# A change to a kernel

A Trainium2 kernel in raw Bass for eight cores. Each change is traced through the code before it is run; then its result is given, and at the end why.

## The inputs

From the reference program:

~~~python
D_MODEL = 2048
BATCH = 16
SEQ = 2048
DEPTH = 1
PLE_DIM = 256
GLA_HEADS = 4
GLA_DK = D_MODEL // 16
GLA_DV = D_MODEL // 8
GLA_RANK = 16
GLA_TAU = 16.0
GLA_CHUNK = 64
SWA_Q_HEADS = 16
SWA_KV_HEADS = 4
SWA_HEAD_DIM = D_MODEL // 32
WINDOW = 128
D_FF = 4 * D_MODEL
EPS = 1e-6
NEG = -1e30
BRANCH_A_WIDTH = GLA_HEADS * GLA_DV
BRANCH_B_WIDTH = SWA_Q_HEADS * SWA_HEAD_DIM
SPLIT_SIZES = [
    GLA_HEADS * GLA_DK,
    GLA_HEADS * GLA_DK,
    GLA_HEADS * GLA_DV,
    GLA_HEADS * GLA_DV,
    GLA_RANK,
    SWA_Q_HEADS * SWA_HEAD_DIM,
    SWA_KV_HEADS * SWA_HEAD_DIM,
    SWA_KV_HEADS * SWA_HEAD_DIM,
    D_MODEL,
    D_MODEL,
]
IN_WIDTH = sum(SPLIT_SIZES)
SPLITS = [int(s) for s in np.cumsum(SPLIT_SIZES)[:-1]]
kernel_name = "hybrid_gla_swa_sink_alibi_block"
def setup_inputs(seed: int = 0) -> dict:
    key = jax.random.key(seed)
    ks = jax.random.split(key, 20)
    f32 = jnp.float32
    def nrm(k, shape, scale):
        return jax.random.normal(k, shape, f32) * scale
    def gain(k, shape):
        return 1.0 + 0.05 * jax.random.normal(k, shape, f32)
    return {
        "x": nrm(ks[0], (BATCH, SEQ, D_MODEL), 1.0),
        "p": nrm(ks[1], (DEPTH, BATCH, SEQ, PLE_DIM), 1.0),
        "norm_mix": gain(ks[2], (DEPTH, D_MODEL)),
        "w_in": nrm(ks[3], (DEPTH, D_MODEL, IN_WIDTH), D_MODEL ** -0.5),
        "w_decay": nrm(ks[4], (DEPTH, GLA_RANK, GLA_HEADS * GLA_DK), GLA_RANK ** -0.5),
        "b_decay": nrm(ks[5], (DEPTH, GLA_HEADS * GLA_DK), 0.1),
        "gla_norm": gain(ks[6], (DEPTH, GLA_DV)),
        "attn_sinks": nrm(ks[7], (DEPTH, SWA_Q_HEADS), 0.5),
        "w_branch_a": nrm(ks[8], (DEPTH, BRANCH_A_WIDTH, D_MODEL), BRANCH_A_WIDTH ** -0.5),
        "w_branch_b": nrm(ks[9], (DEPTH, BRANCH_B_WIDTH, D_MODEL), BRANCH_B_WIDTH ** -0.5),
        "w_out": nrm(ks[10], (DEPTH, D_MODEL, D_MODEL), D_MODEL ** -0.5),
        "norm_mlp": gain(ks[11], (DEPTH, D_MODEL)),
        "w_up": nrm(ks[12], (DEPTH, D_MODEL, D_FF), D_MODEL ** -0.5),
        "w_down": nrm(ks[13], (DEPTH, D_FF, D_MODEL), D_FF ** -0.5),
        "norm_ple": gain(ks[14], (DEPTH, D_MODEL)),
        "w_ple_gate": nrm(ks[15], (DEPTH, D_MODEL, D_MODEL), D_MODEL ** -0.5),
        "w_ple_proj": nrm(ks[16], (DEPTH, PLE_DIM, D_MODEL), PLE_DIM ** -0.5),
        "norm_final": gain(ks[17], (D_MODEL,)),
    }
~~~

## The kernel

This version passes the check below. Parts that the changes do not touch are left out, as marked.

~~~python
import numpy as np
import concourse.bass as bass
import concourse.mybir as mybir
from concourse.bass_utils import run_bass_kernel_spmd
from collections import namedtuple
F32 = mybir.dt.float32
I32 = mybir.dt.int32
BF16 = mybir.dt.bfloat16
AF = mybir.ActivationFunctionType
ALU = mybir.AluOpType
AX = mybir.AxisListType
D = 2048
T = 512
EPS = 1e-6
N_CORES = 8
SLOPES = [2.0 ** (-8.0 * (h + 1) / 16.0) for h in range(16)]
C_GAIN, C_SINK, C_GN, C_TRI, C_DIST, C_ID, C_END = 0, 64, 80, 336, 464, 720, 848
A_QT, A_KT, A_VT, A_G2 = 0, 4096, 8192, 16384
A_YAT, A_YBT = 24576, 32768
A_PB0, A_PTB0, A_T = 40960, 45056, 49152
A_ACT, A_ASUM, A_XB = 0, 16384, 36864
A_Y, A_Z, A_US = 55296, 59392, 63488
A_ACT1, A_H0, A_R0 = 16384, 32768, 65536
A_X1, A_X1B = 40960, 24576
A_END = 67584
PIECE = 1024
NSTG = 4
SLAB = 4608
SLAB7 = 7168
PAIR_SLAB = 9216
PIECE7 = 1792
RING1 = 26880
RING0 = RING1 - NSTG * PIECE * 2
CONV_SHARE = (0.04, 0.2, 0.38, 0.38)
NLD = 8
W_OF = {2: 0, 5: 256, 6: 512, 7: 768, 1: 1024, 3: 1280, 4: 1536}
Step = namedtuple("Step", "kind t a banks tmp slab first last n")
class Values:
    def __init__(self, nc, counted):
        self.nc = nc
        self.counted = counted
        self.value = {}
        self.count = {}
        self.sems = {}
    def sem(self, name):
        if name not in self.sems:
            self.sems[name] = self.nc.alloc_semaphore(name)
        return self.sems[name]
    def up(self, name, *keys, by=1):
        self.count[name] = self.count.get(name, 0) + by
        for k in keys:
            assert k not in self.value, k
            self.value[k] = (name, self.count[name])
        return self.sem(name), by
    def at(self, *key):
        if self.counted is None:
            return self.sem("pe_dense"), 1
        name, n = self.counted[key]
        return self.sem(name), n
def slab_plan():
    plan = []
    def simple(name, w, c0, kc=16, ncols=256, r0=0):
        plan.append((name, [(w, r0, kc, c0, ncols, 0, ncols)]))
# ... lines 64 to 97 left out
def slab_len(pcs):
    return max(off - off % rl + kc * rl for (_, _, kc, _, _, off, rl) in pcs)
def is_mlp(name):
    return name[:2] in ("up", "dn")
# ... lines 102 to 114 left out
def quadrants(base):
    return ((base, 1, 0), (base + 256, 0, 0), (base + 512, 1, 1), (base + 768, 0, 1))
# ... lines 117 to 134 left out
def cast_engine(name, p):
    if is_mlp(name):
        return ("pool", "act", "pool", "act")[p]
    if name[:2] in ("wo", "pg"):
        return ("pool", "act", "pool", "act", "act")[p]
    return ("pool", "pool", "act", "pool", "pool")[p]
def sum_engine(p):
    return ("dve", "pool", "dve", "dve")[p]
class Order:
    def __init__(self, nt, tps):
# ... lines 145 to 151 left out
        self.seven = [mlp[i] and i // self.ns > 1 for i in range(nt * self.ns)]
        self.pair = [mlp[i] and i // self.ns == 1 for i in range(nt * self.ns)]
        self.lens = [PAIR_SLAB if self.pair[i] else SLAB7 if self.seven[i] else slab_len(self.plan[i % self.ns][1])
                     for i in range(nt * self.ns)]
        self.staged = [i // self.ns <= self.conv[i % self.ns] for i in range(nt * self.ns)]
        self.wb = [i // self.ns == self.conv[i % self.ns] and i // self.ns + 1 < nt for i in range(nt * self.ns)]
        self.items = []
        self.sp_items = []
# ... lines 160 to 179 left out
    def put(self, time, kind, t, *a, d=0, ab=0, tmp=0, slab=None, first=False, last=False):
        self.items.append((time, (kind, t, a, d, ab, tmp, slab, first, last)))
    def sp(self, time, kind, *a):
        self.sp_items.append((time, (kind,) + a))
    def is7(self, t, name):
        return self.seven[t * self.ns + self.sid[name]]
    def squares(self, s):
        kind, a = s.kind, s.a
# ... lines 188 to 200 left out
    def square_order(self):
        self.turn, turns = {}, []
        for s in self.steps:
            for which, k in self.squares(s):
                if k > 0:
                    n = len(turns)
                    self.turn[s.t, which, k] = (n % 2, turns[n - 2] if n >= 2 else None)
                    turns.append((s.t, which, k))
    def first_use(self):
        seen = set()
        self.opens = set()
        for s in self.steps:
            if s.kind in ("up", "dn", "ub", "db"):
                q = 0 if s.kind in ("up", "ub") else s.a[0]
                k = (s.kind, s.t, q)
                if k not in seen:
                    seen.add(k)
                    self.opens.add((s.kind, s.t) + s.a)
    def group(self, kind, t, *a, dur=3.46, slab=None, of=None, first=False, last=False, ab=0, tmp=0):
        i = None if slab is None else (t if of is None else of) * self.ns + self.sid[slab]
        if first:
            self.slab_start[i] = self.clock
        self.clock += dur
        self.put(self.clock, kind, t, *a, d=1, ab=ab, tmp=tmp, slab=i, first=first, last=last)
        return self.clock
    def mixer(self, t):
        t0 = self.clock
        put = self.put
# ... lines 229 to 328 left out
        put = self.put
# ... lines 330 to 344 left out
        put = self.put
# ... lines 346 to 358 left out
                put(e + (2.6 if j < 7 else 1.6), "um", t, q, j)
                put(e + 3.15, "asum", t, q, j)
            if q == 3:
                d0 = self.clock
            for j in range(8):
                b, e = self.block("db", t, q, j, slab="dn%d_%d" % (q, j))
                put(b + 1.8, "dy", t, q, j)
                put(b + 3.6, "dz", t, q, j)
                put(e + 0.1, "dx", t, q, j)
        if nxt:
            n = t + 1
            for i in range(2):
                self.sp(m0 + 4.0 + i, "xb", n, i)
                self.sp(m0 + 64.0 + 16.0 * i, "xb", n, 2 + i)
                self.sp(d0 + 32.0 + 20.0 * i, "xb", n, 4 + i)
            for k in range(8):
                put(m0 + 30.0 + 5.0 * k, "nsq", n, k)
                put(m0 + 100.0 + 5.0 * k, "nsq", n, 8 + k)
            put(m0 + 159.0, "rms", n, "mix", ab=1)
            for k in range(8):
                put(d0 + 3.0 + 4.0 * k, "na", n, 8 + k)
                put(d0 + 66.0 + 4.0 * k, "na", n, k)
    def gated(self, t):
        put = self.put
        p0 = self.clock
        put(p0 + 7.81, "rms", t, "ple", ab=1)
        for j in range(8):
            for c in range(2):
                f = 2 * j + c
                e = self.group("pg", t, f, dur=3.9, slab="pg%d" % j, first=c == 0, last=c == 1, ab=1, tmp=1)
                put(max(e + 0.02, p0 + 7.82 + 0.01 * f), "pge", t, f)
        put(self.clock + 0.1, "pgl", t)
    def pair_gated(self):
        put = self.put
        p0 = self.clock
        put(p0 + 3.91, "rms", 0, "ple", ab=1)
        put(p0 + 11.6, "rms", 1, "ple", ab=1)
        for n in range(4):
            self.sp(p0 + 1.0 + 8.0 * n, "xb", 2, n)
        for k in range(16):
            put(p0 + 22.0 + 4.2 * k, "nsq", 2, k)
        put(p0 + 95.0, "rms", 2, "mix", ab=1)
        for n in range(18):
            if n == 8:
                n0 = self.clock
            for t in range(2):
                j = n - 2 * t
                for c in range(2):
                    if 0 <= j < 8:
                        e = self.group("pg", t, 2 * j + c, dur=3.9, slab="pg%d" % j, of=1, first=c + t == 0,
                                       last=c + t == 2, ab=1, tmp=1)
                        put(e + 0.02, "pge", t, 2 * j + c)
            if n == 7:
                e0 = self.clock
                put(e0 - 7.7, "pgl", 0)
                put(e0 + 10.0, "rms", 0, "fin", ab=1)
        put(self.clock + 0.1, "pgl", 1)
        for n, k in enumerate((8, 9, 10, 11, 12, 13, 14, 15, 0, 1, 2, 3, 4, 5, 6, 7)):
            put(n0 + 1.0 + 0.85 * n, "na", 2, k)
    def block(self, kind, t, *a, slab, tmp=0):
        i = t * self.ns + self.sid[slab]
        self.slab_start[i] = b = self.clock
        self.clock += 6.13
        self.put(b + 0.01, kind, t, *a, d=4, tmp=tmp, slab=i, first=True, last=True)
        return b, self.clock
    def tail(self):
        t = self.nt - 1
        self.put(self.end + 1.0, "rms", t, "fin", ab=1)
        for n, k in enumerate((8, 9, 10, 11, 12, 13, 14, 15, 0, 1, 2, 3, 4, 5, 6, 7)):
            self.put(self.end + 2.0 + n, "fn", t, k)
        for n, g in enumerate((2, 3, 0, 1)):
            self.sp(self.end + 100.0 + n, "out", t, g)
    def loads(self):
        self.piece = {}
        self.pieces = []
        self.uses = sorted(self.slab_start, key=lambda i: self.slab_start[i])
        for i in self.uses:
            t, s = divmod(i, self.ns)
            start = self.slab_start[i]
            if self.staged[i]:
                ln = 4 * PIECE if self.pair[i] else self.lens[i]
                for p in range((ln + PIECE - 1) // PIECE):
                    self.piece[i, p] = len(self.pieces)
                    self.pieces.append((i, p))
                    self.sp(start - 24.0 + 0.1 * p, "stg", i, p)
                    if self.pair[i]:
                        self.put(start - 9.0 + 1.7 * p, "wsum", t, i, p, sum_engine(p))
                    else:
                        self.put(start - 9.0 + 1.7 * p, "cast", t, i, p, cast_engine(self.names[s], p))
                if self.wb[i]:
                    self.sp(start + (2.0 if self.pair[i] else -3.0), "wb", i)
            else:
                self.sp(start - 20.5, "ld", i)
        self.n_pieces = [sum((i, p) in self.piece for p in range(5)) for i in range(self.nt * self.ns)]
    def ring(self):
        self.off, self.over, self.stage_before, self.over_stage = {}, {}, {}, {}
        pos, live, pieces, known = 0, [], [], set()
        for n, i in enumerate(self.uses):
            for p in range(5 if self.staged[i] else 0):
                if (i, p) in self.piece:
                    b = self.piece[i, p] % NSTG
                    c = RING0 + 2 * PIECE * b
                    self.over_stage[i, p] = [x[0] for x in live if x[1] < c + 2 * PIECE and x[2] > c
                                             and (x[0], b) not in known]
                    known.update((j, b) for j in self.over_stage[i, p])
                    pieces.append((i, p))
            lent = not any(self.staged[x] for x in self.uses[n:n + 5])
            cap = RING1 if lent else RING0
            ln = self.lens[i]
            if pos + ln > cap:
                pos = 0
            hit = [x for x in live if x[1] < pos + ln and x[2] > pos]
            live = [x for x in live if x not in hit] + [(i, pos, pos + ln)]
            self.off[i] = pos
            self.over[i] = [x[0] for x in hit]
            self.stage_before[i] = pieces[-NSTG:] if pos + ln > RING0 else []
            pos += ln
    def number(self):
        nd = na = nf = nb = 0
        out = []
        held = {}
        of = {"uy": "ub", "uz": "ub", "uw": "ub", "ux": "ub", "uc": "ub", "um": "ub", "dy": "db", "dz": "db", "dx": "db",
              "upe": "up", "pge": "pg"}
        for _, (kind, t, a, d, ab, tmp, slab, first, last) in self.items:
            if kind in of:
                banks, f, n = held[of[kind], t, a]
                out.append(Step(kind, t, a, banks, f, None, False, False, n))
                continue
            banks, f, n = [], [], None
            if kind in ("ub", "db"):
                n = nb
                nb += 1
                if n % 2:
                    d, ab = 0, 4
            for _ in range(d):
                banks.append((nd % 4, nd // 4))
                nd += 1
            for _ in range(ab):
                banks.append((4 + na % 4, na // 4))
                na += 1
            for _ in range(tmp):
                f.append((nf % 4, nf // 4))
                nf += 1
            held[kind, t, a] = (banks, f, n)
            out.append(Step(kind, t, a, banks, f, slab, first, last, n))
        return out
def evac_engine(kind, n):
    if kind in ("q", "k"):
        return "act" if n % 2 == 0 else "dve"
    if kind == "v":
        return "dve" if n % 4 == 3 else "act"
    if kind == "sq":
        return "act" if n % 2 == 0 else "dve"
    return {"gz": "act", "sk": "act", "sv": "dve"}[kind]
def emit(nc, counted, n_seq, seq_len):
    NT = n_seq * seq_len // T
    TPS = seq_len // T
    order = Order(NT, TPS)
    NS = order.ns
    V = Values(nc, counted)
    up, at = V.up, V.at
    last_t = NT - 1
    x_d = nc.dram_tensor("x", [NT, 128, 16, T], F32, kind="ExternalInput").ap()
    p_d = nc.dram_tensor("p", [NT, 128, 2, T], F32, kind="ExternalInput").ap()
    cst_d = nc.dram_tensor("cst", [128, C_END], F32, kind="ExternalInput").ap()
    wdx_d = nc.dram_tensor("wdx", [17, 512], F32, kind="ExternalInput").ap()
    wgz_f = nc.dram_tensor("wgz_f", [128, 256], F32, kind="ExternalInput").ap()
    wf = nc.dram_tensor("wf", [NS, 128, SLAB], F32, kind="ExternalInput").ap()
    out_d = nc.dram_tensor("out", [NT, 128, 16, T], F32, kind="ExternalOutput").ap()
    wsc = nc.dram_tensor("wsc", [NS, 128, SLAB7], BF16).ap()
    h_d = nc.dram_tensor("h_parked", [128, 16, T], F32).ap()
    A = nc.alloc_sbuf_tensor
    hT = A("hT", [128, 16, T], F32)
    U = [A("u%d" % i, [128, 16, T], BF16) for i in range(2)]
    ring = A("ring", [128, RING1], BF16)
    cst = A("cst_sb", [128, C_END], F32)
    smask = A("smask", [128, T], BF16)
    identb = A("identb", [128, 128], BF16)
    onesb = A("onesb", [128, 128], BF16)
    wdec = A("wdec", [32, 512], BF16)
    wgz = A("wgz", [128, 16, 16], BF16)
# ... lines 540 to 552 left out
    banks = [nc.alloc_psum_tensor("bank%d" % i, [128, 512], F32) for i in range(8)]
    def view(base, off, nbytes, dt, pat=None, **kw):
        flat = base[:] if len(base.shape) == 2 else base[:].rearrange("p a b -> p (a b)")
        if base.dtype != BF16:
            flat = flat.bitcast(BF16)
        a = flat[:, off // 2:(off + nbytes) // 2]
        if dt != BF16:
            a = a.bitcast(dt)
        if pat:
            a = a.rearrange(pat, **kw)
        return a
    def av(off, nbytes, dt, pat=None, **kw):
        return view(arena, off, nbytes, dt, pat, **kw)
    AB = "p (a b) -> p a b"
# ... lines 567 to 606 left out
    def bcast(ap, n):
        return bass.AP(ap.tensor, ap.offset, [list(ap.ap[0]), [0, n]] + [list(d) for d in ap.ap[1:]])
    def gain(n, k):
        return gains[:, 16 * n + k:16 * n + k + 1]
    def slab(i):
        return ring[:, order.off[i]:order.off[i] + order.lens[i]]
    def slab3(i, kc, n):
        return slab(i)[:, 0:kc * n].rearrange("p (k c) -> p k c", k=kc)
    def span(i, p):
        return PIECE * p, min(PIECE * (p + 1), 4 * PIECE if order.pair[i] else order.lens[i])
    def weights7(i, m, kk):
        c = PIECE7 * (kk // 2) + W_OF[m] + 128 * (kk % 2)
        return slab(i)[:, c:c + 128]
    def weights_plain(i, c, k):
        p, o = k // 4, 128 * (k // 2 % 2)
        if c == k % 2:
            o += PIECE7 * p + W_OF[3 if c == 0 else 4]
        else:
            o += SLAB7 + 512 * p + (0 if c else 256)
        return slab(i)[:, o:o + 128]
    def u_sums(t):
        return view(U[1 - t % 2], 0, 16384, BF16, AB, a=8), us1
    def act_sums():
        return asum[:, :, 0:1024], asum[:, :, 1024:1280]
    def moving(nat, sums, m, kk):
        ab, corner = sums
        if m == 1:
            return corner[:, kk, :]
        if m == 2:
            return nat[:, 2 * kk, 0:256]
        if m == 5:
            return nat[:, 2 * kk + 1, 256:512]
        return ab[:, kk, 256 * {4: 0, 3: 1, 6: 2, 7: 3}[m]:256 * {4: 0, 3: 1, 6: 2, 7: 3}[m] + 256]
    def corners(pair):
        ap = pair.rearrange("p a b -> p (a b)")
        return bass.AP(ap.tensor, ap.offset, [list(ap.ap[0]), [768, 2], [1, 256]])
    def middle(pair):
        return pair.rearrange("p a b -> p (a b)")[:, 256:768]
    def quads(ap, o, step):
        return bass.AP(ap.tensor, ap.offset + o, [list(ap.ap[0]), [step, 2], [1, 256]])
    def twice(ap):
        return bass.AP(ap.tensor, ap.offset, [list(ap.ap[0]), [0, 2], [1, 256]])
    def two(ap):
        return ap.rearrange("p (a b) -> p a b", a=2)
    def resid(t):
        return h0 if t == 0 else hT
    def next_x(t, k):
        if t == 1:
            return x1[0][:, k, :] if k < 12 else x1[1][:, k - 12, :]
        return x2[:, k, :] if t == 2 else xb[:, k % 8, :]
    def per_layer(t):
        return svx[:, 0:4, :].rearrange("p a b -> p (a b)").rearrange("p (k c) -> p k c", k=2) if t == 1 else pT[:]
    def rstd_of(t, which):
        if (t, which) in ((0, "mlp"), (1, "ple")):
            return r0
        return rB[:, 0 if which == "mix" else 1, :]
    def sum_of(t, which):
        if (t, which) in ((1, "ple"), (2, "mix")):
            return rB[:, 0, :]
        return fin1 if (t, which) == (1, "fin") else acc[:]
    def before(t, which):
        early = {(1, "mix"): None, (0, "mlp"): (1, "mix"), (1, "mlp"): (0, "mlp"), (0, "ple"): (1, "mlp"),
                 (1, "ple"): (0, "ple"), (2, "mix"): (1, "ple"), (0, "fin"): (2, "mix"), (1, "fin"): (0, "fin")}
        if (t, which) in early:
            return early[t, which]
        if which == "mlp":
            return (t - 1, "fin")
        if which == "mix":
            return (t - 1, "mlp")
        if which == "ple":
            return (t + 1, "mix") if t < last_t else (t, "mlp")
        return (t, "ple")
    def stored(t, g):
        return ("park", g) if t == 1 else ("out", t - 1, g)
    def tok(m):
        return slice(m * 128, (m + 1) * 128)
    def key0(t, m):
        return 128 if t % TPS == 0 and m == 0 else 0
    def sq_scratch(t):
        return sqTs[1 - t % 2], (zz0s[1 - t % 2], zz1)
    def pe_program(pe):
        def open_bank(b):
            if b[1] > 0:
                pe.wait_ge(*at("bank", b[0], b[1] - 1))
            return banks[b[0]]
        def open_slab(s):
            i = s.slab
            if not s.first:
                return
            if order.staged[i]:
                for p in range(order.n_pieces[i]):
                    pe.wait_ge(*at("cast1" if order.pair[i] else "cast", i, p))
            else:
                pe.wait_ge(*at("ld", i))
        def keys_of(s, *more):
            return more + ((("slab", s.slab),) if s.last else ())
        def dense(s, lhs, rhs, kc, n_out=128, arrives=None):
            pb = open_bank(s.banks[0])
            open_slab(s)
            for k in range(kc):
                if arrives is not None:
                    arrives(k)
                ins = pe.matmul(pb[0:n_out, :], lhsT=lhs(k), rhs=rhs(k), start=(k == 0), stop=(k == kc - 1))
            ins.then_inc(*up("pe_dense", *keys_of(s, ("mm", s.kind, s.t) + s.a)))
        def dense_tok(s, u, m0):
            pb = open_bank(s.banks[0])
            open_slab(s)
            w = slab3(s.slab, 16, 256)
            for half in range(2):
                for k in range(16):
                    ins = pe.matmul(pb[:, 256 * half:256 * half + 256], lhsT=u[:, k, tok(m0 + half)], rhs=w[:, k, :],
                                    start=(k == 0), stop=(k == 15))
            ins.then_inc(*up("pe_dense", *keys_of(s, ("mm", s.kind, s.t) + s.a)))
        def seven(s, nat, sums, arrives):
            X, Z, W, R = [banks[b[0]] for b in s.banks]
# ... lines 722 to 726 left out
            def product(m, kks):
                for kk in kks:
                    if kk == 0 and m in opens:
                        open_bank(s.banks[opens[m]])
                    ins = pe.matmul(place[m], lhsT=weights7(s.slab, m, kk), rhs=moving(nat, sums, m, kk),
                                    start=(kk == 0 and m in opens), stop=(kk == 7 and m in (3, 2, 1, 6)))
                return ins
# ... lines 734 to 756 left out
                def arrives(k, n=a[0]):
                    if kind == "q" and n == 0:
                        pe.wait_ge(*at("na", t, k))
# ... lines 760 to 783 left out
                def arrives(k, n=a[0]):
                    if n == 0:
                        pe.wait_ge(*at("mg", t, k))
# ... lines 787 to 789 left out
                def arrives(k):
                    if opens:
                        pe.wait_ge(*at("u1", t, k))
                dense(s, lambda k: weights_plain(s.slab, a[1] % 2, k), lambda k: u[:, k, :], 16, arrives=arrives)
            elif kind == "ub":
                def arrives(kk):
                    pe.wait_ge(*at("usum", t, kk))
# ... lines 797 to 799 left out
                def arrives(k, q=a[0]):
                    if opens:
                        pe.wait_ge(*at("act", t, q, k))
# ... lines 803 to 805 left out
                def arrives(kk, q=a[0]):
                    pe.wait_ge(*at("asum", t, q, kk))
# ... lines 808 to 930 left out
                        ins = pe.matmul(py[:, 64 * jj:64 * jj + 64], lhsT=PTb[kvp][:, 2 * jj + hh, :],
                                        rhs=svx[:, m + hh, 64 * kv:64 * kv + 64], start=(n == 0),
                                        stop=(n == len(halves) - 1))
                ins.then_inc(*up("pe_swa", ("spv", t, un)))
            elif kind == "sytr":
                m = a[0]
                ptb = open_bank(s.banks[0])[:, :].bitcast(BF16)
                pe.wait_ge(*at("ybn", t, 2 * m))
                pe.wait_ge(*at("ybn", t, 2 * m + 1))
                for c in range(8):
                    ins = pe.transpose(ptb[:, 128 * c:128 * c + 128], ybn[m % 2][:, 128 * c:128 * c + 128], identb[:])
                ins.then_inc(*up("pe_swa", ("sytr", t, m)))
    def act_program(act):
        def square(t, which, k):
            if k == 0:
                if (t, which) == (1, "ple"):
                    act.wait_ge(*at("na", 1, 7))
                elif (t, which) == (0, "fin"):
                    act.wait_ge(*at("acc", 0, "ple", 15))
                elif (t, which) == (1, "fin"):
                    act.wait_ge(*at("go_done", 1))
                elif (t, which) == (2, "mlp"):
                    act.wait_ge(*at("acc", 0, "fin", 15))
                elif before(t, which) is not None:
                    act.wait_ge(*at("acc", *before(t, which), 15))
                dst = sum_of(t, which)
            else:
                buf, old = order.turn[t, which, k]
                if old is not None:
                    act.wait_ge(*at("acc", *old))
                dst = sqf[:, buf, :]
            src = next_x(t, k) if which == "mix" else hT[:, k, :] if which == "mlp" else resid(t)[:, k, :]
            act.activation(out=dst, in_=src, func=AF.Square).then_inc(*up("act_square", ("sq2", t, which, k)))
        for k in range(16):
            if k % 4 == 0:
                act.wait_ge(*at("x0", k // 4))
            if k >= 3:
                act.wait_ge(*at("sq0mm", k - 3))
            act.activation(out=fA[:, 1 + k % 3, :].bitcast(BF16)[:, 0:T], in_=hT[:, k, :],
                           func=AF.Square).then_inc(*up("act_square", ("sq0", k)))
        act.wait_ge(*at("sq0mm", 15))
        act.activation(out=rB[:, 0, :], in_=banks[7][:, :], func=AF.Ln, bias=EPS, scale=1.0 / D).then_inc(
            *up("act_norm", ("ln0",)))
        act.wait_ge(*at("ln0"))
        act.activation(out=rB[:, 0, :], in_=rB[:, 0, :], func=AF.Exp, scale=-0.5).then_inc(
            *up("act_norm", ("rstd", 0, "mix")))
        for s in order.steps:
            kind, t, a = s.kind, s.t, s.a
            if kind == "start" and t == 2:
                act.wait_ge(*at("acc", 1, "fin", 15))
                act.wait_ge(*at("sst", 1, 3))
                act.activation(out=Sbf[:], in_=Sst[:], func=AF.Copy).then_inc(*up("act_gla", ("sbf2",)))
            elif kind in ("q", "k", "sq", "sk", "gz") and evac_engine(kind, a[0] if a else 0) == "act":
                pb = banks[s.banks[0][0]]
                act.wait_ge(*at("mm", kind, t, *a))
                if kind == "sk":
                    if t % TPS and a[0] == 0:
                        act.wait_ge(*at("kv_moved", t))
                    dst, src = skx[:, a[0], 128:640], pb[:, :]
                elif kind == "gz":
                    dst, src = gzx[0:16, :], pb[0:16, :]
                else:
                    dst, src = {"q": qT, "k": kT, "sq": sq_scratch(t)[0]}[kind][:, a[0], :], pb[:, :]
                act.activation(out=dst, in_=src, func=AF.Copy).then_inc(
                    *up("act_proj", ("bank",) + s.banks[0], (kind, t) + a))
            elif kind == "v" and evac_engine("v", 2 * a[0] + a[1]) == "act":
                j, mp = a
                act.wait_ge(*at("mm", "v", t, j, mp))
                act.activation(out=vt[:, 2 * mp:2 * mp + 2, 256 * j:256 * j + 256],
                               in_=banks[s.banks[0][0]][:, :].rearrange("p (a b) -> p a b", a=2),
                               func=AF.Copy).then_inc(*up("act_proj", ("bank",) + s.banks[0], ("v", t, j, mp)))
            elif kind in ("r", "gate"):
                act.wait_ge(*at("mm", kind, t, *a))
                if s.tmp[0][1] > 0:
                    act.wait_ge(*at("tmp", s.tmp[0][0], s.tmp[0][1] - 1))
                keys = [("th", kind, t) + a]
                if kind == "gate":
                    keys.append(("bank",) + s.banks[0])
                act.activation(out=fA[:, s.tmp[0][0], :], in_=banks[s.banks[0][0]][:, :], func=AF.Tanh,
                               scale=0.5).then_inc(*up("act_gate", *keys))
            elif kind == "cast" and a[2] == "act":
                i, p = a[0], a[1]
                q0, q1 = span(i, p)
                act.wait_ge(*at("stg", i, p))
                for j in order.over[i]:
                    act.wait_ge(*at("slab", j))
                    if order.wb[j]:
                        act.wait_ge(*at("wb", j))
                act.activation(out=slab(i)[:, q0:q1], in_=stg[order.piece[i, p] % NSTG][:, 0:q1 - q0],
                               func=AF.Copy).then_inc(*up("act_cast", ("cast", i, p)))
            elif kind == "wsum":
                i, p = a[0], a[1]
                act.wait_ge(*at("stg", i, p))
                for j in order.over[i]:
                    act.wait_ge(*at("slab", j))
                    if order.wb[j]:
                        act.wait_ge(*at("wb", j))
                o, o2 = PIECE7 * p + W_OF[3], SLAB7 + 512 * p
                src = stg[order.piece[i, p] % NSTG]
                act.activation(out=slab(i)[:, o:o + 512], in_=src[:, 256:768], func=AF.Copy)
                act.activation(out=two(slab(i)[:, o2:o2 + 512]), in_=quads(src, 0, 768), func=AF.Copy).then_inc(
                    *up("act_cast", ("cast1", i, p)))
            elif kind == "wo":
                act.wait_ge(*at("h1", t, a[0]))
                square(t, "mlp", a[0])
            elif kind == "upe":
                q, k = a
                act.wait_ge(*at("upf", t, q, k))
                act.activation(out=act_pair[t][:, k, :], in_=fA[:, s.tmp[0][0], :], func=AF.Square).then_inc(
                    *up("act_mlp", ("act", t, q, k), ("tmp",) + s.tmp[0]))
            elif kind in ("uy", "dy"):
                if s.n >= 2:
                    act.wait_ge(*at("ys_read", s.n - 2))
                act.wait_ge(*at("y", s.n))
                keys = [("ys", s.n)] + ([("bank",) + s.banks[0]] if kind == "uy" else [])
                act.activation(out=ysb[s.n % 2][:], in_=banks[s.banks[0][0]][:, :], func=AF.Copy).then_inc(
                    *up("act_seven", *keys))
            elif kind == "uz":
                if ("zs_read", s.n - 2) in order.zs_reads:
                    act.wait_ge(*at("zs_read", s.n - 2))
                act.wait_ge(*at("z", s.n))
                act.activation(out=zsb[s.n % 2][:], in_=banks[s.banks[1][0]][:, :], func=AF.Copy).then_inc(
                    *up("act_seven", ("bank",) + s.banks[1], ("zs", s.n)))
            elif kind == "uc":
                q, j = a
                act.wait_ge(*at("f2", s.n))
                act.activation(out=corners(actb[:, 2 * j:2 * j + 2, :]), in_=two(fA[:, s.tmp[0][0], :]),
                               func=AF.Square).then_inc(*up("act_mlp", ("tmp",) + s.tmp[0], ("actc", t, q, j)))
            elif kind == "um":
                q, j = a
                act.wait_ge(*at("f1", s.n))
                act.activation(out=middle(actb[:, 2 * j:2 * j + 2, :]), in_=fA[:, s.tmp[1][0], :], func=AF.Square).then_inc(
                    *up("act_mlp", ("tmp",) + s.tmp[1], ("act7", t, q, j)))
            elif kind == "dn" and a[0] == 3:
                act.wait_ge(*at("u2", t, a[1]))
                square(t, "ple", a[1])
            elif kind == "dx" and a[0] == 3:
                for f in (2 * a[1], 2 * a[1] + 1):
                    act.wait_ge(*at("u2", t, f))
                    square(t, "ple", f)
            elif kind == "nsq":
                k = a[0]
                if k % 4 == 0:
                    act.wait_ge(*at("xb", t, k // 4))
                square(t, "mix", k)
            elif kind == "rms":
                which = a[0]
                r = rstd_of(t, which)
                act.wait_ge(*at("rms", t, which))
                if which == "mix":
                    act.wait_ge(*at("na", t - 1, 7))
                elif which == "mlp":
                    if t > 1:
                        act.wait_ge(*at("fn", t - 1, 7))
                elif which == "ple":
                    if t == 0:
                        act.wait_ge(*at("upf", 1, 3, 15))
                    elif t == 1:
                        act.wait_ge(*at("upf", 0, 3, 15))
                    else:
                        act.wait_ge(*at("f1", order.blk["ub", t, 3, 7]))
                else:
                    act.wait_ge(*at("pgz", t, 15))
                    if t == 0:
                        act.wait_ge(*at("pgz", 0, 15))
                    elif t == 1:
                        act.wait_ge(*at("fn", 0, 7))
                act.activation(out=r, in_=banks[s.banks[0][0]][:, :], func=AF.Ln, bias=EPS, scale=1.0 / D).then_inc(
                    *up("act_norm", ("bank",) + s.banks[0], ("rln", t, which)))
                act.wait_ge(*at("rln", t, which))
                act.activation(out=r, in_=r, func=AF.Exp, scale=-0.5).then_inc(*up("act_norm", ("rstd", t, which)))
            elif kind == "pge":
                act.wait_ge(*at("pgz", t, a[0]))
                z = fA[:, s.tmp[0][0], :]
                act.activation(out=z, in_=z, func=AF.Tanh, scale=0.5).then_inc(*up("act_gate", ("pgt", t, a[0])))
                for which, k in order.squares(s):
                    act.wait_ge(*at("h3", t, k))
                    square(t, which, k)
            elif kind == "pgl":
                act.wait_ge(*at("h3", t, 15))
                square(t, "fin", 15)
# ... lines 1112 to 1194 left out
    def dve_program(dve):
        def small(key, wait=None):
            return up("dve_gla", key)
# ... lines 1198 to 1211 left out
        dve.wait_ge(*at("const"))
        def add_halves(pair, ab, corner, key):
            flat = pair.rearrange("p a b -> p (a b)")
            dve.tensor_tensor(out=ab[:, 0:256], in0=flat[:, 512:768], in1=flat[:, 0:256], op=ALU.subtract)
            dve.tensor_tensor(out=ab[:, 256:512], in0=flat[:, 256:512], in1=flat[:, 768:1024], op=ALU.subtract)
            dve.tensor_tensor(out=two(ab[:, 512:1024]), in0=pair[:, :, 0:256], in1=pair[:, :, 256:512], op=ALU.add)
            dve.tensor_tensor(out=corner, in0=flat[:, 0:256], in1=flat[:, 768:1024], op=ALU.add).then_inc(
                *up("dve_sums", key))
        def finish_pg(t, f, tmp, pp):
            z = fA[:, tmp[0], :]
            dve.wait_ge(*at("pgt", t, f))
            dve.wait_ge(*at("mm", "pp", t, f))
            dve.scalar_tensor_tensor(out=z, in0=z, scalar=1.0, in1=banks[pp[0]][:, :], op0=ALU.add,
                                     op1=ALU.mult).then_inc(*up("dve_pg", ("bank",) + pp, ("pgm", t, f)))
            dve.wait_ge(*at("pgm", t, f))
            h = resid(t)[:, f, :]
            dve.scalar_tensor_tensor(out=h, in0=z, scalar=0.5, in1=h, op0=ALU.mult,
                                     op1=ALU.add).then_inc(*up("dve_pg", ("h3", t, f), ("tmp",) + tmp))
        held = None
        for s in order.steps:
# ... lines 1232 to 1279 left out
            elif kind == "wsum" and a[2] == "dve":
# ... lines 1281 to 1283 left out
                for j in order.over[i]:
                    dve.wait_ge(*at("slab", j))
                    if order.wb[j]:
                        dve.wait_ge(*at("wb", j))
                dve.tensor_tensor(out=dst[:, 0:512], in0=src[:, 0:512], in1=src[:, 512:1024], op=ALU.add)
                dve.tensor_tensor(out=two(dst[:, 512:1024]), in0=quads(src, 0, 768), in1=two(src[:, 256:768]),
                                  op=ALU.subtract)
                dve.tensor_tensor(out=dst[:, 1024:1280], in0=src[:, 256:512], in1=src[:, 512:768],
                                  op=ALU.add).then_inc(*up("dve_cast", ("cast", i, p)))
            elif kind == "bra":
                br, j, c = a
# ... lines 1295 to 1381 left out
            elif kind == "dz":
                q, j = a
                pair = hT[:, 2 * j:2 * j + 2, :]
                X, Z, W = [banks[b[0]] for b in s.banks[0:3]]
                if q > 0:
                    dve.wait_ge(*at("h2p", t, q - 1, j))
                    dve.wait_ge(*at("h2d", t, q - 1, j))
                dve.wait_ge(*at("z", s.n))
                dve.tensor_tensor(out=middle(pair), in0=Z[:, :], in1=middle(pair), op=ALU.add).then_inc(
                    *up("dve_seven", ("dz", s.n)))
                dve.tensor_tensor(out=corners(pair), in0=corners(pair), in1=two(Z[:, :]), op=ALU.subtract).then_inc(
                    *up("dve_seven", ("bank",) + s.banks[1], ("dzc", s.n)))
                dve.wait_ge(*at("ys", s.n))
                dve.wait_ge(*at("dzc", s.n))
                dve.tensor_tensor(out=corners(pair), in0=two(X[:, :]), in1=corners(pair), op=ALU.add).then_inc(
                    *up("dve_seven", ("bank",) + s.banks[0], ("dy", s.n)))
                dve.wait_ge(*at("w", s.n))
                dve.wait_ge(*at("dy", s.n))
                dve.tensor_tensor(out=corners(pair), in0=twice(W[:, 0:256]), in1=corners(pair), op=ALU.add).then_inc(
                    *up("dve_seven", ("bank",) + s.banks[2], ("dw", s.n)))
            elif kind == "dx":
                q, j = a
                pair = hT[:, 2 * j:2 * j + 2, :]
                dve.wait_ge(*at("x", s.n))
                dve.wait_ge(*at("dw", s.n))
                dve.tensor_tensor(out=corners(pair), in0=two(banks[s.banks[3][0]][:, :]), in1=corners(pair),
                                  op=ALU.add).then_inc(*up("dve_seven", ("bank",) + s.banks[3], ("h2d", t, q, j)))
                if q == 3:
# ... lines 1410 to 1601 left out
    def pool_program(pool):
        pool.dma_start(out=wgz[:], in_=wgz_f.rearrange("p (kc c) -> p kc c", kc=16), max_dma_last_dim=8192).then_inc(
            *up("wgz_load", ("wgz",), by=16))
        def add(t, which, k):
            pool.wait_ge(*at("sq2", t, which, k))
            if k >= 2:
                pool.wait_ge(*at("acc", t, which, k - 1))
            else:
                pool.wait_ge(*at("sq2", t, which, 0))
            if k == 15 and before(t, which) is not None:
                pool.wait_ge(*at("rms", *before(t, which)))
            total = sum_of(t, which)
            pool.tensor_tensor(out=accb[:] if k == 15 else total, in0=total, in1=sqf[:, order.turn[t, which, k][0], :],
                               op=ALU.add).then_inc(*up("pool_norm", ("acc", t, which, k)))
        for s in order.steps:
            kind, t, a = s.kind, s.t, s.a
            if kind == "pT":
                if t == 1:
                    pool.wait_ge(*at("spv", t, 7))
                elif t > 1:
                    pool.wait_ge(*at("mm", "pp", 0 if t == 2 else t - 1, 15))
                pool.dma_start(out=per_layer(t), in_=p_d[t], max_dma_last_dim=8192).then_inc(
                    *up("p_load%d" % (t % 2), ("pT", t), by=16))
            elif kind == "cast" and a[2] == "pool":
                i, p = a[0], a[1]
                q0, q1 = span(i, p)
                pool.wait_ge(*at("stg", i, p))
                for j in order.over[i]:
                    pool.wait_ge(*at("slab", j))
                    if order.wb[j]:
                        pool.wait_ge(*at("wb", j))
                pool.tensor_copy(out=slab(i)[:, q0:q1], in_=stg[order.piece[i, p] % NSTG][:, 0:q1 - q0]).then_inc(
                    *up("pool_cast", ("cast", i, p)))
            elif kind == "bra" and a[0] == 1:
                fi = 4 * a[1] + a[2]
                tmp = order.gate_tmp[t, 1, a[1], a[2]]
                pool.wait_ge(*at("gb", t, fi))
                pool.tensor_tensor(out=mgT[:, fi, :], in0=fA[:, tmp[0], :], in1=hT[:, fi, :], op=ALU.add).then_inc(
                    *up("pool_merge", ("mg", t, fi), ("tmp",) + tmp))
            elif kind == "wsum" and a[2] == "pool":
                i, p = a[0], a[1]
                src, dst = stg[order.piece[i, p] % NSTG], slab(i)[:, PIECE7 * p:PIECE7 * p + PIECE7]
                pool.wait_ge(*at("stg", i, p))
                for j in order.over[i]:
                    pool.wait_ge(*at("slab", j))
                    if order.wb[j]:
                        pool.wait_ge(*at("wb", j))
                pool.tensor_tensor(out=dst[:, 0:512], in0=src[:, 0:512], in1=src[:, 512:1024], op=ALU.add)
                pool.tensor_tensor(out=two(dst[:, 512:1024]), in0=quads(src, 0, 768), in1=two(src[:, 256:768]),
                                   op=ALU.subtract)
                pool.tensor_tensor(out=dst[:, 1024:1280], in0=src[:, 256:512], in1=src[:, 512:768],
                                   op=ALU.add).then_inc(*up("pool_cast", ("cast", i, p)))
            elif kind == "uz":
                t2, t1 = fA[:, s.tmp[0][0], :], fA[:, s.tmp[1][0], :]
                y, z = ysb[s.n % 2], zsb[s.n % 2]
                if s.tmp[0][1] > 0:
                    pool.wait_ge(*at("tmp", s.tmp[0][0], s.tmp[0][1] - 1))
                if s.tmp[1][1] > 0:
                    pool.wait_ge(*at("tmp", s.tmp[1][0], s.tmp[1][1] - 1))
                pool.wait_ge(*at("ys", s.n))
                pool.wait_ge(*at("zs", s.n))
                pool.tensor_tensor(out=t2, in0=y[:], in1=z[:], op=ALU.subtract).then_inc(
                    *up("pool_seven", ("ut2", s.n)))
                pool.tensor_tensor(out=t1[:, 0:256], in0=y[:, 256:512], in1=z[:, 0:256], op=ALU.add)
                pool.tensor_tensor(out=t1[:, 256:512], in0=y[:, 0:256], in1=z[:, 256:512], op=ALU.add).then_inc(
                    *up("pool_seven", ("ut", s.n), ("ys_read", s.n), ("zs_read", s.n)))
            elif kind == "dz":
                q, j = a
                mid, y = middle(hT[:, 2 * j:2 * j + 2, :]), ysb[s.n % 2]
                pool.wait_ge(*at("ys", s.n))
                pool.wait_ge(*at("dz", s.n))
                pool.tensor_tensor(out=mid[:, 0:256], in0=mid[:, 0:256], in1=y[:, 256:512], op=ALU.add)
                pool.tensor_tensor(out=mid[:, 256:512], in0=mid[:, 256:512], in1=y[:, 0:256], op=ALU.add).then_inc(
                    *up("pool_seven", ("ys_read", s.n), ("h2p", t, q, j)))
            for which, k in order.squares(s):
                if k > 0:
                    add(t, which, k)
    def sp_program(sp):
        sp.dma_start(out=cst[:], in_=cst_d[:, :]).then_inc(*up("c_load", ("cld",), by=16))
        for g in range(4):
            sp.dma_start(out=hT[:, 4 * g:4 * g + 4, :], in_=x_d[0][:, 4 * g:4 * g + 4, :]).then_inc(
                *up("x_load%d" % g, ("x0", g), by=16))
        sp.dma_start(out=fA[0:17, 0, :], in_=wdx_d[:, :]).then_inc(*up("wd_load", ("cld2",), by=16))
        for e in order.sp_steps:
            kind, a = e[0], e[1:]
            if kind == "stg":
                i, p = a
                n = order.piece[i, p]
                q0, q1 = span(i, p)
                if n >= NSTG:
                    sp.wait_ge(*at("cast", *order.pieces[n - NSTG]))
                    if order.pair[order.pieces[n - NSTG][0]]:
                        sp.wait_ge(*at("cast1", *order.pieces[n - NSTG]))
                for j in order.over_stage[i, p]:
                    sp.wait_ge(*at("slab", j))
                sp.dma_start(out=stg[n % NSTG][:, 0:q1 - q0], in_=wf[i % NS][:, q0:q1]).then_inc(
                    *up("stage%d" % (n % NSTG), ("stg", i, p), by=16))
            elif kind == "wb":
                i = a[0]
                for p in range(order.n_pieces[i]):
                    sp.wait_ge(*at("cast", i, p))
                    if order.pair[i]:
                        sp.wait_ge(*at("cast1", i, p))
                ln = SLAB7 if order.pair[i] else order.lens[i]
                sp.dma_start(out=wsc[i % NS][:, 0:ln], in_=slab(i)[:, 0:ln]).then_inc(
                    *up("write_back%d" % (i % 4), ("wb", i), by=16))
            elif kind == "ld":
                i = a[0]
                s = i % NS
                for j in order.over[i]:
                    sp.wait_ge(*at("slab", j))
                    if order.wb[j]:
                        sp.wait_ge(*at("wb", j))
                for ip in order.stage_before[i]:
                    sp.wait_ge(*at("cast", *ip))
                    if order.pair[ip[0]]:
                        sp.wait_ge(*at("cast1", *ip))
                sp.wait_ge(*at("wb", order.conv[s] * NS + s))
                sp.dma_start(out=slab(i), in_=wsc[s][:, 0:order.lens[i]]).then_inc(
                    *up("ring%d" % (i % NLD), ("ld", i), by=16))
            elif kind == "x":
                t, g = a
                sp.wait_ge(*at("mg", t, 4 * g + 3))
                sp.dma_start(out=hT[:, 4 * g:4 * g + 4, :], in_=x_d[t][:, 4 * g:4 * g + 4, :]).then_inc(
                    *up("x_load%d" % g, ("x", t, g), by=16))
            elif kind == "xb":
                t, n = a
                c = (0, 4, 8, 12, 0, 4)[n]
                if t == 1:
                    if n < 3:
                        sp.wait_ge(*at("ybT", 0, 3))
                    else:
                        sp.wait_ge(*at("mm", "bra", 0, 0, 3, 3))
                elif t == 2:
                    sp.wait_ge(*at("mm", "dn", n // 2, 3, 15))
                elif n < 2:
                    sp.wait_ge(*at("mm", "bra", t - 1, 1, 3, 3))
                elif n < 4:
                    sp.wait_ge(*at("sq2", t, "mix", 4 * (n - 2) + 3))
                else:
                    sp.wait_ge(*at("na", t, 4 * (n - 2) + 3))
                if t == 1:
                    dst = x1[0][:, c:c + 4, :] if n < 3 else x1[1]
                else:
                    dst = x2[:, c:c + 4, :] if t == 2 else xb[:, 4 * (n % 2):4 * (n % 2) + 4, :]
                sp.dma_start(out=dst, in_=x_d[t][:, c:c + 4, :]).then_inc(
                    *up("next_load%d" % (n % 4), ("xb", t, n), by=16))
            elif kind == "park":
                g = a[0]
                sp.wait_ge(*at("h1", 0, 4 * g + 3))
                sp.dma_start(out=h_d[:, 4 * g:4 * g + 4, :], in_=hT[:, 4 * g:4 * g + 4, :]).then_inc(
                    *up("park_store%d" % g, ("park", g), by=16))
            elif kind == "h0":
                g = a[0]
                sp.wait_ge(*at("park", g))
                sp.wait_ge(*at("mm", "bra", 1, 1, 3, 3))
                sp.dma_start(out=h0[:, 4 * g:4 * g + 4, :], in_=h_d[:, 4 * g:4 * g + 4, :]).then_inc(
                    *up("park_load%d" % g, ("h0", g), by=16))
            elif kind == "out":
                t, g = a
                sp.wait_ge(*at("fn", t, 4 * g + 3))
                sp.dma_start(out=out_d[t][:, 4 * g:4 * g + 4, :], in_=resid(t)[:, 4 * g:4 * g + 4, :]).then_inc(
                    *up("out_store%d" % g, ("out", t, g), by=16))
        for g in range(4):
            sp.wait_ge(*at("out", last_t, g))
    order.gate_tmp = {(s.t,) + s.a: s.tmp[0] for s in order.steps if s.kind == "gate"}
    order.blk = {(s.kind, s.t) + s.a: s.n for s in order.steps if s.kind in ("ub", "db")}
    order.zs_reads = {("zs_read", s.n) for s in order.steps if s.kind == "ub"}
    order.go_banks = {(s.t, s.a[0]): s.banks for s in order.steps if s.kind == "go"}
    with nc.Block() as block:
        @block.sync
        def _(g):
            sp_program(g)
        @block.gpsimd
        def _(g):
            pool_program(g)
        @block.tensor
        def _(g):
            pe_program(g)
        @block.scalar
        def _(g):
            act_program(g)
        @block.vector
        def _(g):
            dve_program(g)
    return V.value
def build(n_seq=2, seq_len=2048):
    counted = emit(bass.Bass("TRN2", target_bir_lowering=False, dynamic_dma_scratch_size=1024), None, n_seq, seq_len)
    nc = bass.Bass("TRN2", target_bir_lowering=False, dynamic_dma_scratch_size=1024)
    emit(nc, counted, n_seq, seq_len)
    return nc
def make_consts(norm_mix, norm_mlp, norm_ple, norm_final, attn_sinks, gla_norm):
    c = np.zeros((128, C_END), np.float32)
    for n, g in enumerate((norm_mix, norm_mlp, norm_ple, norm_final)):
        c[:, C_GAIN + 16 * n:C_GAIN + 16 * (n + 1)] = np.asarray(g, np.float32).reshape(16, 128).T
    c[:, C_SINK:C_SINK + 16] = np.asarray(attn_sinks, np.float32).reshape(1, 16)
# ... lines 1798 to 1807 left out
def to_tiles(a):
    n, d = a.shape
    return np.ascontiguousarray(a.reshape(n // T, T, d // 128, 128).transpose(0, 3, 2, 1))
def from_tiles(a):
    nt, _, kc, _ = a.shape
    return a.transpose(0, 3, 2, 1).reshape(nt * T, kc * 128)
_NC_CACHE = {}
def kernel(x, p, norm_mix, w_in, w_decay, b_decay, gla_norm, attn_sinks, w_branch_a, w_branch_b,
           w_out, norm_mlp, w_up, w_down, norm_ple, w_ple_gate, w_ple_proj, norm_final):
    x = np.asarray(x, np.float32)
    B, SEQ, _ = x.shape
# ... lines 1819 to 1850 left out
~~~

## The check

Each version is built for the chip and then run in the instruction-level simulator with its race detector on. The run must end, and the outputs must be finite and agree with the reference within bounds. A version can fail by a data race, a semaphore race, a deadlock, NaN or inf, wrong values, a read of memory that it has not written, or a refusal by the build. The simulator fills memory that was never written with NaN and refuses most reads of bytes that still belong to an earlier tile.

## Change 1, to the kernel above

~~~diff
--- before.py
+++ after.py
@@ -446,7 +446,7 @@
                     else:
                         self.put(start - 9.0 + 1.7 * p, "cast", t, i, p, cast_engine(self.names[s], p))
                 if self.wb[i]:
-                    self.sp(start + (2.0 if self.pair[i] else -3.0), "wb", i)
+                    self.put(start + (2.0 if self.pair[i] else -3.0), "wb", t, i)
             else:
                 self.sp(start - 20.5, "ld", i)
         self.n_pieces = [sum((i, p) in self.piece for p in range(5)) for i in range(self.nt * self.ns)]
@@ -1018,6 +1018,15 @@
                         act.wait_ge(*at("wb", j))
                 act.activation(out=slab(i)[:, q0:q1], in_=stg[order.piece[i, p] % NSTG][:, 0:q1 - q0],
                                func=AF.Copy).then_inc(*up("act_cast", ("cast", i, p)))
+            elif kind == "wb":
+                i = a[0]
+                for p in range(order.n_pieces[i]):
+                    act.wait_ge(*at("cast", i, p))
+                    if order.pair[i]:
+                        act.wait_ge(*at("cast1", i, p))
+                ln = SLAB7 if order.pair[i] else order.lens[i]
+                act.dma_start(out=wsc[i % NS][:, 0:ln], in_=slab(i)[:, 0:ln]).then_inc(
+                    *up("write_back%d" % (i % 4), ("wb", i), by=16))
             elif kind == "wsum":
                 i, p = a[0], a[1]
                 act.wait_ge(*at("stg", i, p))
@@ -1696,15 +1705,6 @@
                     sp.wait_ge(*at("slab", j))
                 sp.dma_start(out=stg[n % NSTG][:, 0:q1 - q0], in_=wf[i % NS][:, q0:q1]).then_inc(
                     *up("stage%d" % (n % NSTG), ("stg", i, p), by=16))
-            elif kind == "wb":
-                i = a[0]
-                for p in range(order.n_pieces[i]):
-                    sp.wait_ge(*at("cast", i, p))
-                    if order.pair[i]:
-                        sp.wait_ge(*at("cast1", i, p))
-                ln = SLAB7 if order.pair[i] else order.lens[i]
-                sp.dma_start(out=wsc[i % NS][:, 0:ln], in_=slab(i)[:, 0:ln]).then_inc(
-                    *up("write_back%d" % (i % 4), ("wb", i), by=16))
             elif kind == "ld":
                 i = a[0]
                 s = i % NS
~~~

### Trace

1. The hunks in order.
 - `loads`: the `wb` entry leaves `self.sp(...)` for `self.put(..., "wb", t, i)`. Times stay at start−3.0, or start+2.0 for pair slabs. It becomes a Step with `a=(i,)`, no banks and no tmp.
 - `act_program`: a new `wb` branch with the same waits (`cast`, plus `cast1` for pairs), the same DMA from `slab(i)` to `wsc[i % NS]`, and the same semaphore `write_back{i%4}`.
 - `sp_program`: the `wb` branch is removed.

2. Does the new Step disturb bank or tmp numbering? `put` defaults give d=0, ab=0, tmp=0, and `number` unpacks the same nine fields. The kind is not in `of`, so `held["wb", t, (i,)]` is stored and nothing is allocated. No printed branch of Pool names `wb`. `squares` is partly left out, so its answer for this kind is unseen. The numbering is unchanged.

3. Is the DMA legal on ACT? The Trainium skill's DMA page has ACT as an HWDGE issuer like SP. This transfer is bf16 SBUF to bf16 DRAM with no cast, and its length and slice are as before. This closes.

4. Could two write-backs share one semaphore while both are in flight? Staged slabs must stay under RING0 = 26880 − 8192 = 18688 elements while staging lives there. Four slabs of 4608 make 18432, so a fifth wraps. Its casts wait on `slab` and `wb` of each slab in `over[i]`, and its own `wb` waits on its casts. That chain uses semaphores and does not depend on the issuing queue. Nothing new appears here.

5. The waits that leave SP are `cast` and `cast1` for the slab. Later `stg` entries on SP still wait on the casts of the piece NSTG earlier. `ld` still waits on `wb` of the converted slab and on the overlapped slabs. The reads of `slab(i)` and `wsc` remain guarded by the same keys.

6. Where does the write-back stand among ACT's own casts? A cast is placed by `self.put(start - 9.0 + 1.7 * p, "cast", ...)`. For a slab of 4096 elements there are four pieces: start−9.0, −7.3, −5.6, −3.9. The write-back at start−3.0 comes after all of them, so it does not stand ahead of its own producer.
 For 4608 elements, `(ln + PIECE - 1) // PIECE` = 5631 // 1024 = 5 pieces. Piece 4 is at start−9.0+6.8 = start−2.2, which is 0.8 after the write-back.

7. Which engine casts piece 4? `cast_engine` returns `("pool", "act", "pool", "act", "act")[p]` for names beginning `wo` or `pg`, so p=4 is ACT. For other non-MLP slabs it is Pool, which can finish while ACT waits, provided Pool needs nothing later from ACT.

8. Does a `pg` or `wo` slab reach five pieces? `slab_plan` and `pack_slabs` are partly or wholly left out. `simple` gives kc=16 × 256 = 4096. SLAB is 4608, exactly 512 more. The `pp` projection has 2 row chunks, so 256 columns take 2 × 256 = 512 elements. The fifth tuple entry and `range(5)` also provide for such slabs. Some `pg` or `wo` slab having a fifth piece is therefore strongly indicated, though the packing itself is unseen.

9. Does such a slab have a write-back? `wb` holds when the tile index equals `conv` and a next tile exists. Here nt = n_seq·seq_len/512, 8 for the default build. `conv` is left out, but CONV_SHARE spreads conversion over four tiles, leaving later tiles.

10. Run ACT for one such slab. Steps are meant to follow item time, and the engine takes them in program order. Cast p=1 and p=3 complete. Then `wb` executes `act.wait_ge(*at("cast", i, 4))`. The only increment carrying that key is in ACT's own later `cast` branch, at start−2.2. ACT cannot pass the wait to reach it. Under the old form SP held this wait and ACT ran on. PE's `open_slab` also waits on that cast, so PE stops, and the rest follow.

11. Pair slabs: the wsum pieces end at start−3.9 and `wb` is at start+2.0, so ACT's `cast1` increments come earlier. The DVE and Pool sums are on other queues. No self-wait arises.

12. Ranking: the self-wait of step 10 is fixed by instruction order and independent of timing, while no data or semaphore ordering was lost. The doubt is only the unseen packing and conversion tile. The forecast is a hang on ACT at the first five-piece `wo` or `pg` slab written back.

Verdict before the run: it deadlocks (chance of passing: 7 in 100).

### Result

The version deadlocked.

~~~text
DeadlockException: Deadlock detected!
simulate(): machine quiescent with 5 timeline(s) still parked — deadlock:
  Core 0: ACT waits for an instruction of its own.
  Core 0: ACT is stuck at I-68193 (EventSemaphore, just before kernel.py:1028): act_cast (Sem111) is 372 and must be >= 373. ACT I-68198 (Activation, kernel.py:1019) would add 1, but comes 5 instructions after this wait, on the same engine; 87 more instructions would add to it.
  Core 0: DVE is stuck at I-78365 (EventSemaphore, just before kernel.py:1447): act_norm (Sem167) is 8 and must be >= 10. ACT I-68208 (Activation, kernel.py:1107) would add 1, but comes 15 instructions after I-68193, where ACT is stuck; 55 more instructions would add to it.
  Core 0: SP is stuck at I-1666 (EventSemaphore, just before kernel.py:1706): act_cast (Sem111) is 372 and must be >= 373. ACT I-68198 (Activation, kernel.py:1019) would add 1, but comes 5 instructions after I-68193, where ACT is stuck; 87 more instructions would add to it.
  Core 0: PL is stuck at I-6796 (EventSemaphore, just before kernel.py:1623): act_square (Sem147) is 95 and must be >= 96. ACT I-68201 (Activation, kernel.py:963) would add 1, but comes 8 instructions after I-68193, where ACT is stuck; 416 more instructions would add to it.
  Core 0: PE is stuck at I-21472 (EventSemaphore, just before kernel.py:819): act_cast (Sem111) is 372 and must be >= 373. ACT I-68198 (Activation, kernel.py:1019) would add 1, but comes 5 instructions after I-68193, where ACT is stuck; 87 more instructions would add to it.
~~~

## Trying a fix

Steps 6, 7 and 10 found this fault: ACT stands at I-68193, before the write-back at kernel.py:1028, needing act_cast 373 from its own cast I-68198. The repair tried here puts the step after every cast of its slab; the last is at start-2.2, so with the step on ACT the offset -3.0 is the fault.

~~~diff
--- before.py
+++ after.py
@@ -447,5 +447,5 @@
                         self.put(start - 9.0 + 1.7 * p, "cast", t, i, p, cast_engine(self.names[s], p))
                 if self.wb[i]:
-                    self.put(start + (2.0 if self.pair[i] else -3.0), "wb", t, i)
+                    self.put(start + (2.0 if self.pair[i] else -2.0), "wb", t, i)
             else:
                 self.sp(start - 20.5, "ld", i)
~~~

At start-2.0 the write-back follows piece 4 at start-2.2, so ACT has issued its own casts first, and Pool's piece 4 is earlier in step order too. Pair slabs already satisfy this. Casts that reuse the bytes also wait for the old slab's use, so they should come well after the moved step. The remaining risk is left-out scheduling that makes ACT's wait close another cycle, or a reused write_back semaphore that lost an ordering through SP; both seem small. Chance of passing: 87 in 100.

The patched version passed the check.

The run confirms that the self-wait is gone and no other fault shows; the patched version was not run on a chip. The patch cures the fault: every awaited count remains, and ACT now reaches its own cast first. It gives up 1.0 of scheduled lead for the write-back. "Pool's piece 4 is earlier in step order too" rests on the left-out sort.

## Why change 1 failed

The deciding rule comes from the code and the message: an engine cannot pass its own wait to reach the increment that meets it. Before the change, SP held the wait, so ACT ran on to the cast.

A chip would hang too (not run): each engine has one instruction stream, and the debugging page of the Trainium skill lists an unsatisfiable set of semaphore waits as a cause of hangs.

The trace in hindsight. The forecast was right. Steps 6, 7 and 10 decided it.

Step 5 says "The waits that leave SP are `cast` and `cast1` for the slab", and the removed SP block shows exactly those. Recounting 4 × 4608 = 18432 and 26880 − 8192 = 18688 agrees with the trace.

Step 8 was an inference about packing, and step 9 rested on an unseen `conv`. The result settles both: some written-back slab has its last awaited cast on ACT after the write-back. The patched version, which changes only the time, agrees. Step 2 left `squares` open for the new kind; the runs reached no fault there.

To carry over. When a DMA with its waits moves to another engine's queue, find which engine makes each awaited increment. Where that is the new engine, check in its program order, last piece included, that the increment precedes the wait. Where it is another engine, check that the increment needs nothing that the new engine issues after the wait.
